# A change to a kernel

A Trainium2 kernel in raw Bass. Each change is traced through the code before it is run; then its result is given, and at the end why.

## The inputs

From the reference program:

~~~python
D_MODEL = 1024
BATCH = 1
SEQ = 512
DEPTH = 1
RET_HEADS = 4
RET_DK = 256
RET_DV = 512
RET_CHUNK = 128
RET_QK_W = RET_HEADS * RET_DK
RET_V_W = RET_HEADS * RET_DV
ATT_GROUPS = ((128, 1), (512, 4), (2048, 16))
N_ATT_GROUPS = len(ATT_GROUPS)
ATT_HEADS_PER_GROUP = 4
ATT_HEAD_DIM = 128
ATT_GROUP_W = ATT_HEADS_PER_GROUP * ATT_HEAD_DIM
N_ATT_HEADS = N_ATT_GROUPS * ATT_HEADS_PER_GROUP
REL_BUCKETS = 32
REL_MAX_DIST = 2048
D_FF = 4 * D_MODEL
N_BRANCHES = 2
RMS_EPS = 1e-6
GN_EPS = 1e-5
ROPE_BASE = 10000.0
IN_SIZES = ([RET_QK_W, RET_QK_W, RET_V_W, RET_V_W]
            + [ATT_GROUP_W] * (3 * N_ATT_GROUPS)
            + [D_MODEL] * N_BRANCHES)
IN_COLS = sum(IN_SIZES)
IN_OFFSETS = [sum(IN_SIZES[:i + 1]) for i in range(len(IN_SIZES) - 1)]
DEPTH_2 = 2
GRID_W = 64
CTX_LEN = 256
N_GROUPS = 4
GROUP_W = D_MODEL // N_GROUPS
HEAD_DIM = 64
N_HEADS = GROUP_W // HEAD_DIM
NA_WIN_ROWS = 8
NA_WIN_COLS = 16
SGU_CHUNK = 128
DIFF_QK_DIM = HEAD_DIM // 2
def setup_inputs(seed=0):
    out = dict(first_inputs(seed))
    for name, value in second_inputs(seed + 1).items():
        if name != "x":
            out[name + "_2"] = value
    return out
def setup_inputs(seed=0):
    import zlib
    import numpy as np
    out = dict(_drawn_inputs(seed))
    spreads = {}
    factors = {'norm1_g': 5.035,
     'ret_gn_g': 8.0,
     'ret_gn_b': 8.0,
     'norm2_g': 3.656,
     'norm1_g_2': 8.0,
     'norm2_g_2': 4.787,
     'na_rpb_2': 38.24,
     'sgu_ln_g_2': 8.0,
     'sgu_ln_b_2': 8.0,
     'sgu_b_2': 8.0,
     'diff_lq1_2': 8.0,
     'diff_lk1_2': 8.0,
     'diff_lq2_2': 8.0,
     'diff_lk2_2': 8.0,
     'diff_subln_g_2': 64.0,
     'final_g_2': 9.058}
    for name, (base, spread) in spreads.items():
        noise = np.random.default_rng([zlib.crc32(name.encode()), seed]).standard_normal(out[name].shape)
        drawn = base * np.exp(spread * noise) if base else spread * noise
        out[name] = __import__('jax').numpy.asarray(drawn.astype(out[name].dtype))
    for name, factor in factors.items():
        out[name] = (out[name] * factor).astype(out[name].dtype)
    return out
~~~

## The kernel

This version passes the check below. Parts that the changes do not touch are left out, as marked.

~~~python
from contextlib import ExitStack
import concourse.bass as bass
from concourse import mybir
F32 = mybir.dt.float32
F32R = mybir.dt.float32r
ALU = mybir.AluOpType
ACT = mybir.ActivationFunctionType
AX = mybir.AxisListType
P = 128
DM = 1024
KT = DM // P
S = 512
SC = 256
FF = 4 * DM
RET_HEADS, RET_DK, RET_DV = 4, 256, 512
# ... lines 16 to 25 left out
GW = 256
HD = 64
# ... lines 28 to 83 left out
class Item:
    def __init__(self, head, tile, of_ctx, group, pos, size):
        self.head, self.tile, self.ctx, self.group, self.pos, self.size = head, tile, of_ctx, group, pos, size
        self.keys = SC if of_ctx else S + SC
def att_items(l):
    its = [Item(h, t, False, h, t, 4) for h in range(4) for t in range(4)]
    if l == 0:
        its += [Item(h, t, True, 4 + h, t, 2) for h in range(4) for t in range(2)]
    return its, 24 * l, 8 * l
def build(nc, d, out):
# ... lines 94 to 102 left out
    with ctx:
        def at(name, shape, dtype, offset):
            return nc.alloc_sbuf_tensor_at(name, shape, dtype, offset=offset)
        def sem(name):
            return ctx.enter_context(nc.semaphore(name))
# ... lines 108 to 140 left out
        lam = at("lam", [P, 4], F32, o + 5056)
# ... lines 142 to 174 left out
        n_sq = [at(f"n_sq{i}", [P, S], F32, F1 + 65536 + 2048 * i) for i in range(2)]
        n_acc = at("n_acc", [P, S], F32, F1 + 69632)
        n_junk = at("n_junk", [P, DM], F32, F1 + 73728)
        n_junkc = at("n_junkc", [P, DM], F32, F1 + 77824)
        n_sqc = at("n_sqc", [P, KT, SC], F32, F1 + 77824)
        n_diag = at("n_diag", [P, 4, P], F32, F1 + 71680)
        n_t = [at(f"n_t{i}", [P, S], F32, F1 + 73728 + 2048 * i) for i in range(2)]
        aqk = at("aqk", [P, 2, GROUPS, 2, S], F32, F1 + 32768)
        av = at("av", [P, GROUPS, 4, 256], F32, F1 + 57344)
        av_raw = [at(f"av_raw{i}", [P, 4, 256], F32, F1 + 4096 + 8192 * i) for i in range(2)]
        bias = at("bias", [P, 4 * S], F32, F1 + 69632)
        bias_g = [at("bias_g0", [P, 2 * P], F32, F1 + 77824), at("bias_g1", [P, 2 * P], F32, F1 + 81920)]
        sb = [at("sb0", [P, 768], F32, CXO), at("sb1", [P, 768], F32, CXO + 3072)]
        pt = at("pt", [P, 6, P], F32, F1 + 78848)
        m_hi = at("m_hi", [P, KT, S], F32R, F1 + 32768)
        m_lo = at("m_lo", [P, KT, S], F32R, F1 + 49152)
        sgb = at("sgb", [P, KT, S], F32, F1 + 65536)
        F2 = F1 + 16384
        mid_hi = [at(f"mid_hi{i}", [P, 4, S], F32R, F2 + 8192 * i) for i in range(2)]
        mid_lo = [at(f"mid_lo{i}", [P, 4, S], F32R, F2 + 16384 + 8192 * i) for i in range(2)]
        midc_hi = [at(f"midc_hi{i}", [P, 4, SC], F32R, F2 + 32768 + 4096 * i) for i in range(2)]
        midc_lo = [at(f"midc_lo{i}", [P, 4, SC], F32R, F2 + 40960 + 4096 * i) for i in range(2)]
        r_t = [at(f"r_t{i}", [P, S], F32, F2 + 49152 + 2048 * i) for i in range(3)]
        x_out = at("x_out", [P, 4, DM], F32, F2)
        CX = at("CX", [P, KT, SC], F32, CXO)
        c_tok = at("c_tok", [P, 2, DM], F32, F1 + 49152)
        hc_hi = at("hc_hi", [P, KT, SC], F32R, F1)
        hc_lo = at("hc_lo", [P, KT, SC], F32R, F1 + 8192)
        sgu = at("sgu", [P, 6, 512], F32, F2)
        fo = at("fo", [P, 2, S], F32, F2 + 12288)
        foc = at("foc", [P, 2, SC], F32, F2 + 16384)
        y_diff = at("y_diff", [P, 6, GW], F32, F2 + 12288)
        y_fo = at("y_fo", [P, 2, S], F32, F2 + 18432)
        y_foc = at("y_foc", [P, 2, SC], F32, F2 + 22528)
        Q2 = F2 + 24576
        naq, nak, dfq, dfk = (at(nm, [P, 2, S], F32, Q2 + 4096 * i) for i, nm in enumerate(("naq", "nak", "dfq", "dfk")))
        naqc, nakc, dfqc, dfkc = (at(nm, [P, 2, SC], F32, Q2 + 16384 + 2048 * i)
                                  for i, nm in enumerate(("naqc", "nakc", "dfqc", "dfkc")))
        nav = at("nav", [P, 6, GW], F32, Q2 + 24576)
        dfv = at("dfv", [P, 6, GW], F32, Q2 + 30720)
        y_sq = at("y_sq", [P, 4, HD], F32, Q2 + 36864)
        y_ss = at("y_ss", [P, 6, 4], F32, Q2 + 37888)
        y_std = at("y_std", [P, 6, 4], F32, Q2 + 37984)
        ln_st = at("ln_st", [P, 6, 6], F32, Q2 + 38080)
        ln_mv = at("ln_mv", [P, 6, 2], F32, Q2 + 38240)
        ln_std = at("ln_std", [P, 6], F32, Q2 + 38304)
        ln_rstd = at("ln_rstd", [P, 6], F32, Q2 + 38336)
        den = at("den", [P, 2, 4], F32, Q2 + 38368)
# ... lines 223 to 229 stand in the diff
        subln = at("subln", [P, HD], F32, Q2 + 40608)
        na_mask = at("na_mask", [P, GRID], F32, Q2 + 40864)
        dft = at("dft", [P, 2, 4, S], F32, H0)
        u_f = at("u_f", [P, 6, 2, GW], F32, H0 + 16384)
        rope2 = at("rope2", [P, 2, S], F32, H0 + 28672)
        ws = at("ws", [P, 4, P], F32, H0 + 32768)
        wst = at("wst", [P, 4, P], F32, H0 + 34816)
        ln_gb = at("ln_gb", [P, 2, GW], F32, H0 + 36864)
        cc = at("cc", [P, 2 * P], F32, H0 + 39424)
        rotm = at("rotm", [P, P], F32, H0 + 40448)
        rot_t = [at(f"rot_t{i}", [P, S], F32, H0 + 40960 + 2048 * i) for i in range(2)]
        dfk_hi = at("dfk_hi", [P, 2, S], F32R, H0 + 43008)
        sbb = [at("sbb0", [P, 768], F32, H0 + 25600), at("sbb1", [P, 768], F32, Q2 + 41120)]
        na_bias = at("na_bias", [P, 4, NB_DR - 1, GRID], F32, H0 + 28672)
        qz_hi = [at(f"qz_hi{i}", [P, 2, S], F32R, H0 + 4096 * i) for i in range(2)]
        qz_lo = [at(f"qz_lo{i}", [P, 2, S], F32R, H0 + 8192 + 4096 * i) for i in range(2)]
        nak_hi = at("nak_hi", [P, 2, S], F32R, Q2 + 8192)
        nakc_hi = at("nakc_hi", [P, 2, SC], F32R, Q2 + 20480)
        nak_lo = at("nak_lo", [P, 2, S], F32R, Q2 + 4096)
        nakc_lo = at("nakc_lo", [P, 2, SC], F32R, Q2 + 18432)
        sba = [at(f"sba{i}", [P, 768], F32, H0 + 16384 + 3072 * i) for i in range(2)]
        pt2 = at("pt2", [P, 6, P], F32, H0 + 22528)
        dfq_hi = at("dfq_hi", [P, 2, S], F32R, F1 + 85152)
        dfqc_hi = at("dfqc_hi", [P, 2, SC], F32R, F1 + 89248)
        dfq_lo = at("dfq_lo", [P, 2, S], F32R, Q2 + 8192)
        dfqc_lo = at("dfqc_lo", [P, 2, SC], F32R, Q2 + 20480)
        qs = at("qs", [P, 8, S], F32R, 8320)
        ks = at("ks", [P, 8, S + SC], F32R, 8320 + 16384)
        qcs = at("qcs", [P, 8, SC], F32R, 8320 + 40960)
        PS = ctx.enter_context(nc.psum_tensor("psum", [P, 8, 512], F32))
        G = [PS[:, i, :] for i in range(4)]
        X0, X1, C0, C1 = (PS[:, i, :] for i in range(4, 8))
        X01 = PS[:, 4:6, :].rearrange("p b n -> p (b n)")[:, 0:768]
        SPAIR = [PS[:, 2 * i:2 * i + 2, :].rearrange("p b n -> p (b n)")[:, 0:768] for i in range(2)]
        S3 = [PS[:, 3 * i:3 * i + 3, :].rearrange("p b n -> p (b n)") for i in range(2)]
        T2 = PS[:, 6:8, :].rearrange("p b n -> p (b n)")[:, 0:768]
        O2 = PS[:, 7, 256:512]
        CB = [C0, C1]
        def result_bank(par, j):
            return CB[par] if j == 2 else G[2 * par + j]
        const_in = sem("const_in")
        vrow_in, vrow3_in = sem("vrow1_in"), sem("vrow3_in")
        x_in = sem("x_in")
        rel_in = sem("rel_in")
        w_in = [sem("w_in0"), sem("w_in1")]
        hi_done, lo_done = sem("w_hi_done"), sem("w_lo_done")
        gemm_done, psum_free = sem("gemm_done"), sem("psum_free")
        vec_t = sem("vec_transposed")
        csil_ready, mod_ready = sem("csil_ready"), sem("mod_ready")
        ada0_in = [sem(f"ada0_in{i}") for i in range(4)]
        ada0_sum, ada0_done = sem("ada0_sum"), sem("ada0_done")
        ada_in = [sem("ada_in0"), sem("ada_in1")]
        ada_sum, ada_mm, ada_evac = sem("ada_sum"), sem("ada_mm"), sem("ada_evac")
        av_out, av_in = [sem("av_out0"), sem("av_out1")], [sem("av_in0"), sem("av_in1")]
        xt_done, xt_read = sem("xt_done"), sem("xt_read")
        rel_ready, u_done, u_read, bias_g_in = (sem(s) for s in ("rel_ready", "u_done", "u_read", "bias_g_in"))
        bias_in = [sem(f"bias_in{r}") for r in range(4)]
        u_out = [sem("u_out0"), sem("u_out1")]
        sq_ready, sq_used, sq_added, ms_ready, std_ready, diag_ready, rstd_ready, nf_ready, nhi_done, hs_ready = (
            sem(s) for s in ("sq_ready", "sq_used", "sq_added", "ms_ready", "std_ready", "diag_ready", "rstd_ready", "nf_ready", "nhi_done", "hs_ready"))
        x_ready, eps_ready = sem("x_ready"), sem("eps_ready")
        csq_ready, csq_used, x_scaled = sem("ctx_squares_ready"), sem("ctx_squares_used"), sem("x_scaled")
        rope_in, decay_in = sem("rope_in"), sem("decay_in")
        roped, s_done, s_masked, pv_done, o_evac, v_centred, gsq_done, var_done, gstd_done, zf_done, zhi_done, zlo_done = (
            sem(s) for s in ("roped", "ret_s_done", "ret_s_masked", "ret_pv_done", "ret_o_evac", "v_centred",
                             "gsq_done", "var_done", "gn_std_done", "z_f32_done", "z_hi_done", "z_lo_done"))
        acc_free = sem("acc_free")
        merged_a = sem("merged_a")
        sc_done, mx_done, exp_done, p_ready, t_done, pt_ready, apv_done, att_hi_done, att_lo_done = (
            sem(s) for s in ("att_scores", "att_max", "att_exp", "att_p", "att_pt_psum", "att_pt",
                             "att_pv", "att_hi", "att_lo"))
        mf_done, mhi_done, mlo_done = sem("merge_f32"), sem("merge_hi"), sem("merge_lo")
        relu_done, midhi_done, midlo_done = sem("relu_done"), sem("mid_hi_done"), sem("mid_lo_done")
        yt_done, yt_evac, out_done = sem("out_transposed"), sem("out_evac"), sem("out_done")
        v3_t, v2_t, v3_done = sem("vec3_transposed"), sem("vec2_transposed"), sem("vec3_done")
        vrow2_in, lam_in, lam_dot, lam_exp = (sem(n_) for n_ in ("vrow2_in", "lam_in", "lam_dot", "lam_exp"))
        rpb_in, nb_out = [sem("rpb_in0"), sem("rpb_in1")], [sem("nb_out0"), sem("nb_out1")]
        ctx_in, ct_done, ct_read = sem("ctx_in"), sem("ct_done"), sem("ct_read")
        cc_in, rope2_in, ws_in, dft_in, ln_in, bb_in = (
            sem(n_) for n_ in ("cc_in", "rope2_in", "ws_in", "dft_in", "ln_in", "bb_in"))
        f1_done, u_evac, rot_done, rot_read, ws_done, wst_ready, f2_done, f2_read = (
# ... lines 311 to 319 stand in the diff
            sem(n_) for n_ in ("na_s", "na_max", "na_exp", "na_t", "na_pt", "na_pv", "na_out"))
        ytp_done, y_hi, y_lo = sem("y_transposed"), sem("y_hi"), sem("y_lo")
        stacked, stacked_c = [sem("stacked0"), sem("stacked1")], sem("stacked_ctx")
        nb_dram = nc.dram_tensor("nb_scratch", [2, 4, GRID, NB_ROW], F32, kind="Internal").ap()
        wada2 = d["ada_w_2"].rearrange("l (k p) n -> l p k n", p=P)
        win2 = d["w_in_2"].rearrange("l (k p) n -> l p k n", p=P)
        wout2 = d["w_out_2"].rearrange("l (k p) n -> l p k n", p=P)
        wf12 = d["w_ff1_2"].rearrange("l (k p) n -> l p k n", p=P)
        wf22 = d["w_ff2_2"].rearrange("l (k p) n -> l p k n", p=P)
        av_dram = nc.dram_tensor("av_scratch", [2, S, 256], F32, kind="Internal").ap()
        u_dram = nc.dram_tensor("u_scratch", [ATT_HEADS, P, UCOLS], F32, kind="Internal").ap()
        win = d["w_in"].rearrange("l (k p) n -> p (l k) n", p=P)
        wro = d["w_ret_out"].rearrange("l (k p) n -> p (l k) n", p=P)
        wao = d["w_att_out"].rearrange("l (k p) n -> p (l k) n", p=P)
        wo = d["w_o"].rearrange("l (k p) n -> p (l k) n", p=P)
        wf1 = d["w_ff1"].rearrange("l (k p) n -> p (l k) n", p=P)
        wf2 = d["w_ff2"].rearrange("l (k p) n -> p (l k) n", p=P)
        wada = d["w_ada"].rearrange("l (k p) n -> p (l k) n", p=P)
        block = ctx.enter_context(nc.Block())
        def feed(sp, load, w1, w2, n0, between=None):
            def first(b, n, p0):
                for j in range(2):
                    load(n + j, (p0 + j) % 2, w1[:, :, bass.ds(512 * b + 256 * j, 256)])
            def second(b, n, p0):
                for j in range(4):
                    load(n + j, (p0 + j) % 2, w2[:, bass.ds(4 * b, 4), 256 * j:256 * j + 256], 4)
            first(0, n0, n0)
            if between is not None:
                between()
            with sp.Fori(0, 3) as i:
                for q in range(2):
                    n = n0 + 2 + 12 * i + 6 * q
                    first(2 * i + q + 1, n, n0)
                    second(2 * i + q, n + 2, n0)
            first(7, n0 + 38, n0)
            second(6, n0 + 40, n0)
            second(7, n0 + 44, n0)
        @block.sync
        def _(sp):
            def load(n, par, src, kt=KT):
                if not (isinstance(n, int) and n < 2):
                    sp.wait_ge(lo_done, n - 1)
                sp.dma_start(raw[par][:, 0:kt], src).then_inc(w_in[par], 16)
            def cols(w, c, k0=0, kt=KT):
                return w[:, k0:k0 + kt, bass.ds(c, 256)]
            sp.dma_start(x_tok[:], d["x"].rearrange("b (t p) n -> p (b t) n", p=P)).then_inc(x_in, 16)
            sp.dma_start(ident[:], d["ident"]).then_inc(const_in, 16)
            for name, (r0, rows) in V1.items():
# ... lines 368 to 375 left out
            for j, name in enumerate(("diff_lq1_2", "diff_lk1_2", "diff_lq2_2", "diff_lk2_2")):
# ... lines 377 to 432 left out
            for l in range(2):
# ... lines 434 to 441 left out
                for half in range(2):
                    sp.dma_start(dft[:, half], d["dft"][half].rearrange("(t p) n -> p t n", p=P)).then_inc(dft_in, 16)
                for half, name in enumerate(("sgu_ln_g_2", "sgu_ln_b_2")):
                    sp.dma_start(ln_gb[:, half], bass.AP(d[name].tensor, l * GW, [[0, P], [1, GW]])).then_inc(ln_in, 16)
                sp.dma_start(subln[:], bass.AP(d["diff_subln_g_2"].tensor, l * HD, [[0, P], [1, HD]])).then_inc(ln_in, 16)
                sp.dma_start(na_mask[:], d["na_mask"]).then_inc(ln_in, 16)
                def stack(dst, c0, w, src, quads, a, half, landed):
                    r0, t0 = 64 * a + 32 * half, 2 * a + half
# ... lines 450 to 452 left out
                sp.wait_ge(df_split, 4 * l + 3)
                for a in range(2):
                    for half in range(2):
                        stack(ks, 0, S, dfk_hi, (0, 1), a, half, stacked[a])
                        stack(ks, 0, S, dfk_lo, (2, 3), a, half, stacked[a])
                        stack(qs, 0, S, dfq_hi, (0, 2), a, half, stacked[a])
                        stack(qs, 0, S, dfq_lo, (1, 3), a, half, stacked[a])
                        stack(ks, S, SC, dfkc_hi, (0, 1), a, half, stacked[a])
                        stack(ks, S, SC, dfkc_lo, (2, 3), a, half, stacked[a])
                if l == 0:
                    sp.wait_ge(df_split, 4)
                    for a in range(2):
                        for half in range(2):
                            stack(qcs, 0, SC, dfqc_hi, (0, 2), a, half, stacked_c)
                            stack(qcs, 0, SC, dfqc_lo, (1, 3), a, half, stacked_c)
# ... lines 468 to 477 left out
                sp.wait_ge(df_s, 24 if l == 0 else 40)
# ... lines 479 to 481 left out
            for i in range(8):
                sp.wait_ge(yt_evac, i + 1)
                c_ = slice(512 * (i // 4), 512 * (i // 4) + 512)
                sp.dma_start(out.rearrange("b (t p) n -> p (b t) n", p=P)[:, i % 4, c_],
                             x_out[:, i % 4, c_]).then_inc(out_done, 16)
            sp.wait_ge(out_done, 128)
        @block.tensor
        def _(pe):
# ... lines 490 to 582 left out
            def twin_sums(ks):
                s = norm_count[0]
                for k in ks:
                    pe.wait_ge(sq_ready, 8 * s + k + 1)
                    for t in range(4):
                        c_ = 16 * t + 2 * k
                        mm = pe.matmul(X1[:, c_:c_ + 2], n_sq[k % 2][:, t * P:(t + 1) * P], g_sq[:, k, :], start=True, stop=True)
# ... lines 590 to 613 left out
            for i, a in enumerate((0, 1, 2, 3, 4, 5, 6, 7, 12, 13, 8, 9, 10, 11)):
# ... lines 615 to 625 left out
            def ada_turn(g, par, vecs=1, bank_=C1):
                pe.wait_ge(ada_sum, 4 * g + 4)
# ... lines 628 to 638 left out
            def ret_head(h, n, with_out, first=False):
# ... lines 640 to 657 left out
                for jb, (dst, c0) in enumerate(((X0, 0), (X1, 0), (C0, 0), (C0, 256))):
# ... lines 659 to 682 left out
            def bias_table(head):
# ... lines 684 to 691 left out
                for c, dst in enumerate((X0, X1)):
# ... lines 693 to 816 left out
            def attention(l, kind, sems, score, values, free, last_copied):
                done_t, pt_ok, p_ok, pv, outs = sems
                its, i0, g0 = att_items(l)
                score(0, its[0])
                score(1, its[1])
                for i in range(len(its) + 1):
                    if i + 2 < len(its):
                        score(i + 2, its[i + 2])
                    if i:
                        it = its[i - 1]
                        pe.wait_ge(pt_ok, i0 + i)
                        nt = it.keys // P
                        if it.pos == 0 and nt <= 4:
                            free(it)
                        for t in range(nt):
                            mm = pe.matmul(O2[:, it.pos * HD:(it.pos + 1) * HD], pt2[:, t, :],
                                           values[:, t + 6 - nt, it.head * HD:(it.head + 1) * HD], start=t == 0, stop=t == nt - 1)
                        mm.then_inc(pv, 1)
                    if i < len(its):
# ... lines 836 to 839 left out
                        for t in range(it.keys // P):
                            if t == 4 and it.pos == 0:
# ... lines 842 to 844 left out
            for l in range(2):
# ... lines 846 to 894 left out
                for c in range(2):
                    pe.wait_ge(rot_read, 4 * l + c + 1)
                    for t in range(4):
                        for half in range(2):
                            mm = pe.matmul((X0, X1)[c][:], u_f[:, t, c, half * P:(half + 1) * P], dft[:, half, t, :],
                                           start=t + half == 0, stop=t == 3 and half == 1)
                    mm.then_inc(f2_done, 1)
                if wc:
                    pe.wait_ge(rot_read, 3)
                    for c in range(2):
                        for t in range(2):
                            for half in range(2):
                                mm = pe.matmul(C0[:, 256 * c:256 * c + 256], u_f[:, 4 + t, c, half * P:(half + 1) * P],
                                               dft[:, half, t, 0:S:2], start=t + half == 0, stop=t == 1 and half == 1)
# ... lines 909 to 911 left out
                for t in range(T):
                    for g in range(4):
                        c_ = (t % 2) * GW + g * HD
                        mm = pe.matmul(G[1 + t // 2][:, c_:c_ + HD], wst[:, g, :], sgu[:, t, GW + g * HD:GW + (g + 1) * HD],
# ... lines 916 to 920 left out
                i0, g0 = att_items(l)[1:]
                def df_score(i, it):
                    tok = slice(it.tile * P, (it.tile + 1) * P)
                    if it.pos == 0:
# ... lines 925 to 928 left out
                    if i >= 2:
                        pe.wait_ge(df_e2, i0 + i - 1)
                    for half in range(2):
                        t_ = 2 * it.head + half
                        q_ = (qcs if it.ctx else qs)[:, t_, tok]
                        for a_, b_ in ([(S, S + SC)] if it.ctx else [(0, SC), (SC, S + SC)] if half else [(0, S), (S, S + SC)]):
                            c_ = 768 * half + a_ - (S if it.ctx else 0)
                            mm = pe.matmul(S3[i % 2][:, c_:c_ + b_ - a_], q_, ks[:, t_, a_:b_], start=True, stop=True)
                    mm.then_inc(df_s, 1)
                its = att_items(l)[0]
                groups = its[-1].group + 1
                def df_free(it):
                    if l:
                        pe.wait_ge(na_out, g0)
                    if g0 + it.group:
                        pe.wait_ge(df_out, g0 + it.group)
                def na_free(it):
                    pe.wait_ge(df_out, g0 + groups)
                    if g0 + it.group:
                        pe.wait_ge(na_out, g0 + it.group)
                attention(l, "diff", (df_t, df_pt, df_comb, df_pv, df_out), df_score, dfv, df_free, lambda: None)
                def na_score(i, it):
# ... lines 951 to 953 left out
                    if it.pos == 0:
                        pe.wait_ge(nqz_ready, g0 + it.group + 1)
                    if i < 2:
                        pe.wait_ge(df_e2, i0 + len(its) - 1 + i)
# ... lines 958 to 965 left out
                attention(l, "na", (na_t, na_pt, na_exp, na_pv, na_out), na_score, nav, na_free,
                          lambda: pe.wait_ge(df_pt, i0 + len(its)))
                pe.wait_ge(na_out, att_items(l)[2] + its[-1].group + 1)
                j = 0
                y0 = 16 * l
                for st in range(2 if wc else 1):
                    for c in range(2, 8):
                        if c == 6 and st == 0:
                            pe.wait_ge(yd_ready, l + 1)
# ... lines 975 to 1009 left out
            for half in range(2):
                pe.wait_ge(x_ready, 4 * half + 4)
                for t in range(4):
                    i = 4 * half + t
                    if i >= 2:
                        pe.wait_ge(yt_evac, i - 1)
                    for k in range(4):
                        mm = pe.transpose(G[i % 2][:, k * P:(k + 1) * P], X[:, 4 * half + k, t * P:(t + 1) * P], ident[:])
                    mm.then_inc(yt_done, 1)
        @block.scalar
        def _(act):
# ... lines 1021 to 1154 left out
            act.activation(lam[:, 0:4], lam[:, 0:4], ACT.Exp).then_inc(lam_exp, 1)
# ... lines 1156 to 1158 left out
            for j in range(4):
# ... lines 1160 to 1165 left out
                for c, src in enumerate((X0, X1, C0)):
# ... lines 1167 to 1331 left out
            for l in range(2):
# ... lines 1333 to 1341 left out
                for u in range(9):
# ... lines 1343 to 1348 left out
                    for i, r_ in enumerate((2, 0, 1) if n + u == C_FIRST else range(WITH_CTX[n + u])):
# ... lines 1350 to 1368 left out
                for j, (whole, part) in enumerate(((dfq, dfq_hi), (dfk, dfk_hi), (dfkc, dfkc_hi), (dfqc, dfqc_hi))[0:4 if wc else 3]):
                    if j < 2:
                        act.wait_ge(rot_read, 4 * l + 2 * j + 2)
                    act.copy(part[:], whole[:]).then_inc(df_hi, 1)
# ... lines 1373 to 1378 left out
                its, i0, g0 = att_items(l)
                N_ = len(its)
                first_of = [it for it in its if it.pos == 0]
                def take_pt(i, it, done_t, pt_ok, pv):
# ... lines 1383 to 1385 left out
                    nt = it.keys // P
                    act.copy(pt2[:, 0:nt, :], T2[:, 0:it.keys].rearrange("p (t n) -> p t n", t=nt)).then_inc(pt_ok, 1)
                def df_exps(i, it):
                    act.wait_ge(df_mx, i0 + i + 1)
                    if i >= 2:
                        act.wait_ge(df_t, i0 + i - 1)
                    if it.pos == 0 and it.group > 1:
                        act.wait_ge(df_out, g0 + it.group - 1)
                    for half, (dst, done) in enumerate(((sba[i % 2], df_e1), (sbb[i % 2], df_e2))):
                        act.activation(dst[:, 0:it.keys], S3[i % 2][:, 768 * half:768 * half + it.keys], ACT.Exp,
                                       bias=dneg[:, i % 2, half:half + 1],
                                       accum_out=dden[:, it.group % 2, half, it.pos:it.pos + 1]).then_inc(done, 1)
# ... lines 1398 to 1402 left out
                for i in range(N_):
# ... lines 1404 to 1412 left out
                    take_pt(i, its[i], df_t, df_pt, df_pv)
                for it in first_of[1:4]:
                    nqz_his(it)
                def na_exps(i, it):
# ... lines 1417 to 1419 left out
                    if it.pos == 0 and it.group > 1:
                        act.wait_ge(na_out, g0 + it.group - 1)
                    act.activation(sba[i % 2][:, 0:it.keys], S3[i % 2][:, 0:it.keys], ACT.Exp, bias=stat2[:, i % 2:i % 2 + 1],
                                   accum_out=den[:, it.group % 2, it.pos:it.pos + 1]).then_inc(na_exp, 1)
                na_exps(0, its[0])
                for i in range(N_):
                    if i + 1 < N_:
                        na_exps(i + 1, its[i + 1])
                    if its[i].pos == its[i].size - 1 and its[i].group + 4 < len(first_of):
                        nqz_his(first_of[its[i].group + 4])
# ... lines 1430 to 1432 left out
                act.wait_ge(ss_ready, l + 1)
                act.activation(y_std[:, 0:T, :], y_ss[:, 0:T, :], ACT.Sqrt, bias=eps_t[:, 0:1],
                               scale=1.0 / HD).then_inc(ystd_ready, 1)
                act.wait_ge(na_out, g0 + its[-1].group + 1)
# ... lines 1437 to 1470 left out
        def _(dve):
# ... lines 1472 to 1498 left out
            def one_over_root(out, tiles=4):
# ... lines 1500 to 1502 left out
                dve.reciprocal(out, n_std[:, c % 2, 0:tiles])
# ... lines 1504 to 1576 left out
            def lam_and_sums():
# ... lines 1578 to 1580 left out
                dve.tensor_reduce(lam[:, 0:4], ldot[:].rearrange("p a b c -> p (a b) c"), AX.X, ALU.add).then_inc(lam_dot, 1)
                dve.wait_ge(v3_done, 2)
                dve.wait_ge(lam_exp, 1)
                for l in range(2):
                    dve.tensor_scalar(lam[:, l:l + 1], lam[:, l:l + 1], lam[:, 2 + l:3 + l], LAM_INIT[l], ALU.subtract, ALU.add)
                dve.drain()
                dve.tensor_scalar(lam[:, 0:2], lam[:, 0:2], -1.0, None, ALU.mult)
                dve.memset(accr[:], 0.0)
            def ada_slot(s, i=None, two=True):
                par, kp = s % 2, s % 4
                acc = ada_acc[s // 4 % 2]
                if kp:
                    dve.drain()
                dve.wait_ge(ada_in[par], 16 * (s // 2 + 1) if i is None else 64 * i + 16 * (s // 2 + 1))
                for kk in range(2):
                    k = 2 * kp + kk
                    if kk:
                        dve.drain()
                    for v in range(2 if two else 1):
                        c_ = csil2[:, v, k:k + 1] if two else csil[:, k:k + 1]
                        if k == 0:
                            last = dve.tensor_scalar(acc[:, v, :], ada_raw[par][:, kk, :], c_, None, ALU.mult)
                        else:
                            last = dve.scalar_tensor_tensor(out=acc[:, v, :], in0=ada_raw[par][:, kk, :], scalar=c_,
                                                            in1=acc[:, v, :], op0=ALU.mult, op1=ALU.add)
                last.then_inc(ada_sum, 1)
# ... lines 1607 to 1627 left out
            def z_f32(h):
                dve.wait_ge(gstd_done, h + 1)
                dve.reciprocal(gn_rstd[:], gn_std[:])
# ... lines 1631 to 1668 left out
            def ret_head(h, n, with_out):
# ... lines 1670 to 1697 left out
                for jb, (src, c0) in enumerate(((X0, 0), (X1, 0), (C0, 0), (C0, 256))):
# ... lines 1699 to 1748 left out
            def att_norm(i):
                dve.wait_ge(exp_done, i + 1)
                dve.reciprocal(stat[:, i % 2, 2:3], stat[:, i % 2, 1:2])
# ... lines 1752 to 1891 left out
            for l in range(2):
# ... lines 1893 to 1923 left out
                    dve.bn_stats(ln_st[:, t, :], sgu[:, t, GW:2 * GW])
                dve.drain()
                for t in range(T):
                    last = dve.bn_aggr(ln_mv[:, t, :], ln_st[:, t, :])
                last.then_inc(mv_ready, 1)
                if wc:
                    ada_take2(23, 1)
                dve.wait_ge(psum_free, R(n + 9))
                dve.wait_ge(rope2_in, 16 * (l + 1))
                for j in range(4):
                    src = (dfq, dfk)[j // 2][:, j % 2, :]
                    dve.wait_ge(rot_done, 4 * l + j + 1)
                    if j >= 2:
                        dve.drain()
                    dve.tensor_tensor(rot_t[j % 2][:], (X0, X1, C0, C1)[j][:], rope2[:, 1, :], ALU.mult)
                    dve.tensor_tensor(src, src, rope2[:, 0, :], ALU.mult)
                    dve.drain()
                    dve.tensor_tensor(src, src, rot_t[j % 2][:], ALU.add).then_inc(rot_read, 1)
                for j, (whole, lo_, hi_) in enumerate(((dfq, dfq_lo, dfq_hi), (dfk, dfk_lo, dfk_hi), (dfkc, dfkc_lo, dfkc_hi),
                                                       (dfqc, dfqc_lo, dfqc_hi))[0:4 if wc else 3]):
                    dve.wait_ge(df_hi, 4 * l + j + 1)
                    dve.tensor_tensor(lo_[:], whole[:], hi_[:].bitcast(F32), ALU.subtract).then_inc(df_split, 1)
                dve.wait_ge(lnstd_ready, l + 1)
                dve.wait_ge(ln_in, 64 * (l + 1))
                dve.reciprocal(ln_rstd[:, 0:T], ln_std[:, 0:T])
                dve.tensor_scalar(subln[:], subln[:], 1.0 - LAM_INIT[l], None, ALU.mult)
                dve.drain()
                for t in range(T):
                    dve.tensor_scalar(sgu[:, t, GW:], sgu[:, t, GW:], ln_mv[:, t, 0:1], ln_rstd[:, t:t + 1],
                                      ALU.subtract, ALU.mult)
                dve.drain()
                v_ = sgu[:, 0:T, GW:]
                dve.tensor_tensor(v_, v_, bc(ln_gb[:, 0, :], T), ALU.mult)
                dve.drain()
                dve.tensor_tensor(v_, v_, bc(ln_gb[:, 1, :], T), ALU.add).then_inc(vn_ready, 1)
                for tt in range(T // 2):
                    dve.wait_ge(sg_done, 3 * l + tt + 1)
                    for g in range(4):
                        u_ = sgu[:, 2 * tt:2 * tt + 2, g * HD:(g + 1) * HD]
                        src = G[1 + tt][:].rearrange("p (t n) -> p t n", t=2)[:, :, g * HD:(g + 1) * HD]
                        last = dve.scalar_tensor_tensor(out=u_, in0=src, scalar=vec3[:, 24 + 4 * l + g:25 + 4 * l + g], in1=u_,
                                                        op0=ALU.add, op1=ALU.mult)
                    last.then_inc(sg_out, 1)
                its, i0, g0 = att_items(l)
                N_ = len(its)
                first_of = [it for it in its if it.pos == 0]
                def df_max(i, it):
                    dve.wait_ge(df_s, i0 + i + 1)
# ... lines 1972 to 1985 stand in the diff
                def take(it, exps, sums, pv, dst, outs):
                    r_ = rden[:, it.group % 2, 0:it.size]
                    dve.wait_ge(exps, i0 + items_before(it))
                    dve.reciprocal(r_, sums[:, 0:it.size])
                    dve.drain()
                    dve.wait_ge(pv, i0 + items_before(it))
                    dve.tensor_tensor(dst, O2[:, 0:it.size * HD].rearrange("p (t n) -> p t n", t=it.size),
                                      bass.AP(r_.tensor, r_.offset, [*r_.ap, [0, HD]]), ALU.mult).then_inc(outs, 1)
                def df_dst(it):
                    t0 = 4 if it.ctx else 0
                    return y_diff[:, t0:t0 + it.size, it.head * HD:(it.head + 1) * HD]
                def df_take(it):
                    take(it, df_e1, dden[:, it.group % 2, 0, :], df_pv, df_dst(it), df_out)
                def df_squares(it):
                    t0 = 4 if it.ctx else 0
                    dst = df_dst(it)
                    dve.tensor_tensor(y_sq[:, 0:it.size, :], dst, dst, ALU.mult)
                    dve.drain()
                    return dve.tensor_reduce(y_ss[:, t0:t0 + it.size, it.head], y_sq[:, 0:it.size, :], AX.X, ALU.add)
                for z in (*qz_hi, *qz_lo):
                    dve.memset(z[:].bitcast(F32), 0.0).then_inc(qz_zero, 1)
                df_max(0, its[0])
                df_max(1, its[1])
                for i in range(N_):
                    df_mix(i, its[i])
                    if i + 2 < N_:
                        df_max(i + 2, its[i + 2])
                    if i and its[i - 1].pos == its[i - 1].size - 1:
                        df_take(its[i - 1])
                def mask_bias(h):
                    dve.tensor_tensor(na_bias[:, h], na_bias[:, h], bc(na_mask[:], NB_DR - 1), ALU.add)
                    dve.drain()
                def na_max(i, it):
                    dve.wait_ge(na_s, i0 + i + 1)
                    if not it.ctx:
                        r0 = 6 - 2 * it.tile
                        dve.tensor_tensor(S3[i % 2][:, 0:S], S3[i % 2][:, 0:S],
                                          na_bias[:, it.head, r0:r0 + 8, :].rearrange("p r c -> p (r c)"), ALU.add)
                        dve.drain()
                    dve.tensor_reduce(stat2[:, i % 2:i % 2 + 1], S3[i % 2][:, 0:it.keys], AX.X, ALU.max,
                                      negate=True).then_inc(na_mx, 1)
                def na_take(it):
                    t0 = 4 if it.ctx else 0
                    take(it, na_exp, den[:, it.group % 2, :], na_pv,
                         sgu[:, t0:t0 + it.size, GW + it.head * HD:GW + (it.head + 1) * HD], na_out)
                def nqz_los(it):
                    dve.wait_ge(nqzhi_done, g0 + it.group + 1)
                    r_ = slice(HD * (it.head % 2), HD * (it.head % 2 + 1))
# ... lines 2034 to 2047 left out
                for i in range(N_):
                    if i < 3:
                        nqz_los(first_of[i + 1])
                    if 3 <= i < 3 + len(first_of):
                        last = df_squares(first_of[i - 3])
                        if i - 3 == len(first_of) - 1:
                            last.then_inc(ss_ready, 1)
                            dve.tensor_tensor(yv, yv, bc(subln[:], 4 * T), ALU.mult)
                    if i and its[i - 1].pos == its[i - 1].size - 1:
                        na_take(its[i - 1])
                    if i + 2 < N_:
                        if its[i + 2].pos == 0 and not its[i + 2].ctx:
# ... lines 2060 to 2062 left out
                    if its[i].pos == its[i].size - 1 and its[i].group + 4 < len(first_of):
                        nqz_los(first_of[its[i].group + 4])
                    if i == 6:
                        lo(n + 9, (n + 9) % 2)
                dve.wait_ge(ystd_ready, l + 1)
                dve.reciprocal(y_ss[:, 0:T, :], y_std[:, 0:T, :])
                dve.drain()
                rv_ = y_ss[:, 0:T, :].rearrange("p t h -> p (t h)")
                dve.tensor_tensor(yv, yv, bass.AP(rv_.tensor, rv_.offset, [*rv_.ap, [0, HD]]), ALU.mult).then_inc(yd_ready, 1)
# ... lines 2072 to 2098 left out
                    norm_diag()
                norm_apply(X, scale2[:, 1, 0, :], mod2[l][:, 0, 24:32], hj)
                hj += 1
                if wc:
                    ctx_diag(G[2 * (n % 2)])
                lo(n + 14, (n + 14) % 2)
                if wc:
                    norm_apply(CX, scale2[:, 1, 1, :], mod2[l][:, 1, 24:32], hj, hc_hi, hc_lo, SC, G[2 * (n % 2)])
                    hj += 1
                feed_forward(n + 13, FU[f"end_{l}"], l + 1, nr, 32 + 48 * l,
                             [mod2[l][:, v, 40:48] for v in range(2)], "_0" if wc else None)
            final_norm(vec3[:, 16:24])
        @block.gpsimd
        def _(pool):
            def load_ada(w, c, kp, par):
                pool.dma_start(ada_raw[par][:], w[:, 2 * kp:2 * kp + 2, bass.ds(c, 512)]).then_inc(ada_in[par], 16)
            def loads(w, c0, s0, groups):
                with pool.Fori(0, groups) as i:
                    for kp in range(4):
                        pool.wait_ge(ada_sum, s0 + 4 * i + kp - 1)
                        load_ada(w, c0 + 512 * i, kp, kp % 2)
            for kp in range(2):
                load_ada(wada, 2048, kp, kp)
            for kp in range(2, 4):
                pool.wait_ge(ada_sum, kp - 1)
                load_ada(wada, 2048, kp, kp % 2)
            loads(wada, 2560, 4, 7)
            loads(wada2[0], 0, 32, 6)
            def nb_load(i):
                if i >= 2:
                    pool.wait_ge(nb_out[i % 2], 16 * (i // 2))
                src = bass.AP(d["na_rpb_2"].tensor, i * NB_DR * (2 * NA_COLS - 1),
                              [[0, GRID], [2 * NA_COLS - 1, NB_DR], [1, 2 * NA_COLS - 1]])
                pool.dma_start(rpb[i % 2][:, :, GRID - NA_COLS:GRID + NA_COLS - 1], src).then_inc(rpb_in[i % 2], 16)
            def nb_store(i):
                pool.wait_ge(rpb_in[i % 2], 16 * (i // 2 + 1))
                pool.dma_start(nb_dram[i // 4, i % 4], rpb[i % 2][:].rearrange("p r w -> p (r w)")).then_inc(nb_out[i % 2], 16)
            for s in range(56, 80):
                pool.wait_ge(ada_sum, s - 1)
                load_ada(wada2[0], 512 * ((s - 32) // 4), s % 4, s % 2)
                if s == 57:
                    pool.wait_ge(hs_ready, 16)
                    for buffer in rpb:
                        pool.memset(buffer[:], 0.0)
                    pool.drain()
                    nb_load(0)
                elif 58 <= s < 66:
                    i = s - 58
# ... lines 2147 to 2153 stand in the diff
    c = {"ident": np.eye(P, dtype=f)}
    half = RET_DK // 2
    inv = (np.float64(10000.0) ** (-np.arange(half, dtype=np.float64) / half)).astype(f)
    ang = (np.arange(S, dtype=f)[None, :] * inv[:, None]).astype(np.float64)
    c["rope1"] = np.stack([np.cos(ang), np.sin(ang)], axis=1).astype(f)
    log_g = np.log1p(-(2.0 ** (-5.0 - np.arange(RET_HEADS))))
    rel = np.arange(S)[None, :] - np.arange(P)[:, None]
    c["decay"] = np.stack([np.where(rel >= 0, np.exp(lg * np.maximum(rel, 0)), 0.0) for lg in log_g]).astype(f) * f(RET_DK ** -0.5)
    oh = np.zeros((33, UCOLS), f)
    def bucket(dist):
        big = 16 + (np.log(f(max(dist, 1)) / f(16)) / f(np.log(2048 / 16)) * f(16)).astype(np.int32)
        return dist if dist < 16 else min(int(big), 31)
    for col in range(1024):
        dist = 511 - col
        if 0 <= dist <= 128:
            oh[bucket(dist), col] = 1
        else:
            oh[32, col] = NEG
    for g, dil, every in ((0, 4, 1), (1, 4, 4)):
        for col in range(256):
            m = 127 - col
            if m >= 0 and m % every == 0:
                oh[bucket(m * dil), 1024 + 256 * g + col] = 1
            else:
                oh[32, 1024 + 256 * g + col] = NEG
    c["onehot"] = oh
    k = np.arange(S, dtype=np.int64)
    ang = 2 * np.pi * ((k[:, None] * k[None, :]) % S) / S
    c["dft"] = (np.stack([np.cos(ang), -np.sin(ang)]) / np.sqrt(S * HD)).astype(f)
    k = np.arange(HD)
    ang = 2 * np.pi * ((k[:, None] * k[None, :]) % HD) / HD
    c["cc"] = np.concatenate([np.kron(np.eye(2), np.cos(ang)), np.kron(np.eye(2), np.sin(ang))], axis=1).astype(f)
    nf = DIFF_D // 4
    inv = (np.float64(10000.0) ** (-np.arange(nf, dtype=np.float64) / nf)).astype(f)
    t = np.arange(S)
    by_axis = [(t // GRID).astype(f), (t % GRID).astype(f)]
    ang = np.stack([by_axis[(p % DIFF_D) // (2 * nf)] * inv[p % nf] for p in range(P)]).astype(np.float64)
    c["rope2"] = np.stack([np.cos(ang), np.sin(ang)], axis=1).astype(f)
    rot = np.zeros((P, P), f)
    for m in range(P):
        if (m % (2 * nf)) < nf:
            rot[m + nf, m] = -1
        else:
            rot[m - nf, m] = 1
    c["rotm"] = rot
    col = np.arange(GRID)
    start = np.clip(col - NA_COLS // 2, 0, GRID - NA_COLS)
# ... lines 2201 to 2221 left out
~~~

## The check

Each version is built for the chip and then run in the instruction-level simulator with its race detector on. The run must end, and the outputs must be finite and agree with the reference within bounds. A version can fail by a data race, a semaphore race, a deadlock, NaN or inf, wrong values, a read of memory that it has not written, or a refusal by the build. The simulator fills memory that was never written with NaN and refuses most reads of bytes that still belong to an earlier tile. The race detector takes semaphore waits and drains, with what follows from them, as order. Queue order serves between TensorE's matmuls and transposes, except in the row-tile case below; on another engine it does not order a compute instruction's write after an earlier compute instruction's read, whatever the distance. It also counts as data races, when nothing orders them, two engines on one PSUM bank and 32-partition quadrant, reads included; two matmuls from different row tiles of one tiling mode into one bank and quadrant; and two Pool instructions in which different Q7 cores both read or both write the same 16 partitions, the cores being counted from each operand's start partition. A wait on an engine's compute instruction covers its earlier compute instructions. Most reads of SBUF or PSUM bytes last written under another tensor's name are refused, padding included.

## Change 1, to the kernel above

~~~diff
--- before.py
+++ after.py
@@ -223,7 +223,7 @@
         rden = at("rden", [P, 2, 4], F32, Q2 + 38400)
         dden = at("dden", [P, 2, 2, 4], F32, Q2 + 38432)
         dneg = at("dneg", [P, 2, 2], F32, Q2 + 38496)
-        drec = at("drec", [P, 2], F32, Q2 + 38528)
+        drec = at("drec", [P, 4, 2], F32, Q2 + 38528)
         dfk_lo = at("dfk_lo", [P, 2, S], F32R, Q2 + 12288)
         dfkc_lo = at("dfkc_lo", [P, 2, SC], F32R, Q2 + 22528)
         dfkc_hi = at("dfkc_hi", [P, 2, SC], F32R, Q2 + 38560)
@@ -311,9 +311,9 @@
             sem(n_) for n_ in ("f1_done", "u_evac", "rot_done", "rot_read", "ws_done", "wst_ready", "f2_done", "f2_read"))
         mv_ready, lnstd_ready, vn_ready, sg_done, sg_out = (
             sem(n_) for n_ in ("ln_stats", "ln_std_ready", "v_normed", "sgu_mm", "sgu_out"))
-        (df_s, df_split, df_mx, df_e1, df_e2, df_comb, df_t, df_pt, df_pv, df_out, ss_ready, ystd_ready, yd_ready, df_hi,
+        (df_s, df_split, df_coef, df_mx, df_e1, df_e2, df_comb, df_t, df_pt, df_pv, df_out, ss_ready, ystd_ready, yd_ready, df_hi,
          nqz_ready, qz_zero, nqzhi_done, nk_hi, nk_split) = (
-            sem(n_) for n_ in ("df_s1", "df_split", "df_max", "df_e1", "df_e2", "df_comb", "df_t", "df_pt", "df_pv", "df_out",
+            sem(n_) for n_ in ("df_s1", "df_split", "df_coefficient", "df_max", "df_e1", "df_e2", "df_comb", "df_t", "df_pt", "df_pv", "df_out",
                                "df_squares", "df_std", "df_normed", "df_hi", "nqz_ready", "qz_zero",
                                "nqz_hi_done", "nk_hi", "nk_split"))
         na_s, na_mx, na_exp, na_t, na_pt, na_pv, na_out = (
@@ -1972,14 +1972,9 @@
                     both = S3[i % 2].rearrange("p (h n) -> p h n", h=2)[:, :, 0:it.keys]
                     dve.tensor_reduce(dneg[:, i % 2, :], both, AX.X, ALU.max, negate=True).then_inc(df_mx, 1)
                 def df_mix(i, it):
-                    dve.wait_ge(df_e2, i0 + i + 1)
-                    d1, d2 = (dden[:, it.group % 2, half, it.pos:it.pos + 1] for half in range(2))
-                    dve.reciprocal(drec[:, 0:1], d2)
-                    dve.drain()
-                    dve.tensor_scalar(drec[:, 1:2], drec[:, 0:1], d1, lam[:, l:l + 1], ALU.mult, ALU.mult)
-                    dve.drain()
+                    dve.wait_ge(df_coef, i0 + i + 1)
                     p1 = sba[i % 2][:, 0:it.keys]
-                    dve.scalar_tensor_tensor(out=p1, in0=sbb[i % 2][:, 0:it.keys], scalar=drec[:, 1:2], in1=p1,
+                    dve.scalar_tensor_tensor(out=p1, in0=sbb[i % 2][:, 0:it.keys], scalar=drec[:, i % 2, 1:2], in1=p1,
                                              op0=ALU.mult, op1=ALU.add).then_inc(df_comb, 1)
                 def items_before(it):
                     return sum(x.size for x in its if x.pos == 0 and x.group <= it.group)
@@ -2147,7 +2142,31 @@
                     if i < 7:
                         nb_load(i + 1)
                     nb_store(i)
-            loads(wada2[1], 0, 80, 12)
+            loads(wada2[1], 0, 80, 4)
+            for kp in range(2):
+                pool.wait_ge(ada_sum, 96 + kp - 1)
+                load_ada(wada2[1], 2048, kp, kp)
+            def coefficients(l):
+                its, i0 = att_items(l)[0:2]
+                pool.wait_ge(df_mx, i0 + 1)
+                pool.memset(drec[:, 2, 0:1], -1.0)
+                for i, it in enumerate(its):
+                    d1, d2 = (dden[:, it.group % 2, half, it.pos:it.pos + 1] for half in range(2))
+                    r_, c_ = drec[:, i % 2, 0:1], drec[:, i % 2, 1:2]
+                    pool.wait_ge(df_e2, i0 + i + 1)
+                    if i == 0:
+                        pool.drain()
+                    pool.tensor_tensor(r_, d2, drec[:, 2, 0:1], ALU.pow)
+                    pool.drain()
+                    pool.tensor_tensor(c_, r_, d1, ALU.mult)
+                    pool.drain()
+                    pool.tensor_tensor(c_, c_, lam[:, l:l + 1], ALU.mult).then_inc(df_coef, 1)
+            coefficients(0)
+            for kp in range(2, 4):
+                pool.wait_ge(ada_sum, 96 + kp - 1)
+                load_ada(wada2[1], 2048, kp, kp % 2)
+            loads(wada2[1], 2560, 100, 7)
+            coefficients(1)
 def constants():
     import numpy as np
     f = np.float32
~~~

### Trace

1. The hunks in order.
 - `drec` grows from [P,2] to [P,4,2] F32 at Q2+38528, 8 to 32 bytes.
 - A semaphore `df_coef` is created, with its name in the matching position of the second list.
 - `df_mix` drops its `df_e2` wait, the reciprocal, the scaling and two drains. It waits on `df_coef` and reads `drec[:, i % 2, 1:2]`.
 - Pool splits `loads(wada2[1], 0, 80, 12)` into 4 groups, half a group, `coefficients(0)`, the other half, 7 groups, and `coefficients(1)`. The coefficients use `drec`, `dden` and `lam`.

2. Space. `dneg` is 16 bytes from Q2+38496 and ends at 38512. `drec` spans 38528 to 38560, and `dfkc_hi` starts at 38560, so the two meet without overlap. With Q2 = F1+40960 the bytes are F1+79488 to 79520. `n_sqc` (F1+77824 to 86016), `sgb` (F1+65536 to 81920), `pt` and `n_junkc` cover them in other phases. Is the first Pool write ordered after those users? Pool first waits `df_mx >= i0 + 1`. That increment comes from DVE's `df_max(0)`, which waited on `df_s` from PE, and DVE waited on `df_hi` from ACT earlier. A wait on an engine's compute instruction covers its earlier compute instructions, so uses made before those points precede the memset. A later overwrite by another phase follows DVE's wait for the last `df_coef`, or depends on it through the attention chain.

3. Initialisation. `pool.memset(drec[:, 2, 0:1], -1.0)` is followed at i == 0 by `pool.drain()` before the pow reads it. Slots 0 and 1 are written at [.,0] by pow and at [.,1] by the first mult before any read. `drec[:, 3]` and `drec[:, 2, 1]` are never read. In layer 1 the memset is repeated, so bytes left by `n_sqc` or `sgb` are not read.

4. Arithmetic. Old: 1/d2, times d1, times lam. New: d2 pow -1, times d1, times lam. The operand order is in0 = d2, in1 = -1, which gives d2^-1. d2 is a sum of exponentials whose largest term is 1, hence positive and finite. Only rounding differs. `lam[:, l:l + 1]` is the negated column that was used before.

5. Legality. All operands are SBUF, [P,1], F32 and start at partition 0, so the rule that GpSimd has no PSUM access is not touched. The Trainium skill does not say whether pow is accepted in a Pool `tensor_tensor`; it describes elementwise `tensor_tensor` there as an fp32 path. This stays a residual risk of a refusal, with no printed line against it.

6. Pool against itself. Item i: pow writes r_, drain, mult reads r_ and writes c_, drain, mult in place on c_. Does item i+1 follow without a drain? Its pow writes the other slot's [0] and reads `dden` and `drec[:,2,0]`, none of which item i's last mult writes. Item i+2's pow overwrites r_ of slot i%2, whose reader is followed by drains in items i and i+1. Item i+2's first mult writes c_ with drains since item i. At the layer boundary the memset rewrites [2,0]; its last reader, item 23's pow, has two drains after it. Every operand starts at partition 0, so each partition belongs to the same Q7 core throughout.

7. Pool write of c_ against DVE's read. DVE item 0 reads slot 0, and Pool item 2 rewrites slot 0 after `df_e2 >= i0+3`. ACT's `df_exps(2)` first waits `df_mx >= i0+3`, incremented by `df_max(2)`, which DVE issues after `df_mix(0)`. That wait covers the read. Middle trip: for item 12 Pool needs `df_e2` i0+13, hence `df_mx` i0+13 from `df_max(12)`, placed after `df_mix(10)`. The last trip, item 23 against item 21, has the same form. Between layers, item 0 of layer 1 needs `df_mx` 25, after every layer 0 mix.

8. `dden`. Pool reads group%2 columns; ACT rewrites them two groups later. For group 2 ACT waits `df_out >= g0+1`, incremented in `df_take` of group 0. DVE issues that after `df_mix` of the group's last item, which waited for Pool's coefficient. The Pool reads are therefore complete. Layer 1's groups 0 and 1 are behind `df_mx` of layer 1, hence behind every layer 0 coefficient. DVE's reciprocal in `df_take` beside Pool's reads is read against read.

9. What did the removed wait protect? `df_mix` reads `sbb` and `sba`, written by ACT before `df_e2`. Pool waits `df_e2 >= i0 + i + 1` before the instructions that lead to `df_coef`, so the order follows through Pool. PE's transposes still wait for `df_comb`. `lam` was last written by DVE in `lam_and_sums`, well before `df_mx` 1.

10. Semaphore values. `df_coef` gets 24 increments in layer 0 (i0 = 0) and 16 in layer 1 (i0 = 24), reaching 40. DVE waits 1..24, then 25..40. One instruction stream increments it and no printed line clears it.

11. Ada load count. 4 groups are slots 80..95 with columns 0..2047. Slots 96..99 use column 2048 with kp 0..3, and 7 groups from 2560 are slots 100..127. The total is 12 groups, and each wait is still slot-1. Parities kp and kp%2 match.

12. Can Pool reach `coefficients(0)`? It needs `ada_sum >= 96` for slot 97. DVE runs `ada_take2(23, 1)` before layer 0's attention. By numbering, group 23 is slots 92..95 and PE's `ada_turn` for it waits `ada_sum` 96, so taking its result implies 96 sums. Does DVE want slot 98 before the first `df_mix`? The printed span from that take through the whole `df` loop has no ada slot; earlier calls are left out. Sums running past slot 97 before the take of group 23 would deadlock, but no printed line shows that.

13. Can Pool reach `coefficients(1)`? It must pass `ada_sum >= 126`, so DVE must sum through slot 125 before layer 1's mixes. The take call printed in this loop is under `if wc`, so it belongs to layer 0, which fits sums ending there. The remaining calls are in left-out lines. The final loads do not wait for their own consumption, so slots 126 and 127 need not be summed.

14. Circular wait inside the loop: DVE issues `df_max(0)`, `df_max(1)` and then `df_mix(0)`. ACT's item 0 needs only `df_mx` 1, Pool needs `df_e2` 1 and `df_mx` 1, and DVE then gets `df_coef` 1. Item 2 needs `df_max(2)`, issued after `df_mix(0)`. No cycle appears.

15. Weighing. No race, stale read or value error was found. The riskiest new access is Pool's rewrite of c_ two items on, closed by `act.wait_ge(df_mx, i0 + i + 1)` behind `df_max(i + 2)` on DVE. The remaining doubts are a deadlock through unseen ada slots and the pow operator on Pool. The forecast is a pass.

Verdict before the run: it passes the check (chance of passing: 80 in 100).

### Result

The version passed the check. It also gave the right result on a Trainium2 chip.

## Why change 1 passed

A near version failed with a data race:

~~~text
RaceCondition: Single-core race (core 0)
WRITE(minus_184) without proper synchronization with prior op READ(dfkc_hi_187) that updates stacked1 to 160, but this WRITE only waited on stacked1 >= 0. The prior op is SDMA packets on HWDGE queue of SP (qSPDynamicHW) engines 0,1,2,3,4,5,6,7,8,9,10,11,12,13,14,15 (#221 on engine 0).
Prior Instruction I-663 :  SP DMACopy out=[dt.float32@ks_220_set+198656:[[6144, 32], [3072, 2], [1, 256]]] in=[dt.float32@dfkc_hi_187_set+32768:[[512, 32], [256, 2], [1, 256]]] queue=qSPDynamicHW mode=Copy oob_is_err=True cce_op=AluOpType.bypass single_packet=False ant_dge_precooked=False  update:S[stacked1]+=16
[cut]
~~~

From that version to this one:

~~~diff
--- before.py
+++ after.py
@@ -224,6 +224,5 @@
         dden = at("dden", [P, 2, 2, 4], F32, Q2 + 38432)
         dneg = at("dneg", [P, 2, 2], F32, Q2 + 38496)
-        drec = at("drec", [P, 2, 2], F32, Q2 + 38528)
-        minus = at("minus", [P, 1], F32, Q2 + 38560)
+        drec = at("drec", [P, 4, 2], F32, Q2 + 38528)
         dfk_lo = at("dfk_lo", [P, 2, S], F32R, Q2 + 12288)
         dfkc_lo = at("dfkc_lo", [P, 2, SC], F32R, Q2 + 22528)
@@ -2151,5 +2150,5 @@
                 its, i0 = att_items(l)[0:2]
                 pool.wait_ge(df_mx, i0 + 1)
-                pool.memset(minus[:], -1.0)
+                pool.memset(drec[:, 2, 0:1], -1.0)
                 for i, it in enumerate(its):
                     d1, d2 = (dden[:, it.group % 2, half, it.pos:it.pos + 1] for half in range(2))
@@ -2158,5 +2157,5 @@
                     if i == 0:
                         pool.drain()
-                    pool.tensor_tensor(r_, d2, minus[:], ALU.pow)
+                    pool.tensor_tensor(r_, d2, drec[:, 2, 0:1], ALU.pow)
                     pool.drain()
                     pool.tensor_tensor(c_, r_, d1, ALU.mult)
~~~

The easiest place to break was the constant -1.0 that Pool needs for the pow. `drec = at("drec", [P, 4, 2], F32, Q2 + 38528)` takes 4·2·4 = 32 bytes and ends at Q2+38560, exactly where `dfkc_hi` begins. The constant sits inside it, in `drec[:, 2, 0:1]`, at Q2+38544.

The near version placed `minus` at Q2+38560, on the first word of `dfkc_hi` in each partition. Its message names both: WRITE(minus) against READ(dfkc_hi) by I-663, a DMA on SP's queue that brings `stacked1` to 160. Its source offset 32768 over rows of 512 is partition 64, so it belongs to `a` = 1.

Pool's only new order there was `pool.wait_ge(df_mx, i0 + 1)`. That leads back through `df_max(0)` to PE's first score. PE likely waits only for `stacked[0]` before that score (the lines are left out); the message confirms that the write had waited on `stacked1 >= 0`. So no wait covered the second stack's DMAs.

The deciding rule comes from the message and the check: a compute instruction's write to bytes that a DMA on SP's queue reads needs that DMA's completion to follow from its chain of waits. This version leaves those bytes alone. Elsewhere, reuse of `drec` slots is held by `df_max(i + 2)` after `df_mix(i)`, and by the Pool drains.

The trace in hindsight. Step 2 decided it: "`drec` spans 38528 to 38560, and `dfkc_hi` starts at 38560", which recounts correctly. It did not ask whether `df_mx` covers the SP DMAs, the hazard just past that boundary, and step 15 ranked the rewrite of c_ as riskiest instead. Steps 12 and 13 rested on left-out lines: the numbering of group 23 and the remaining ada sums. Step 9's claim about `df_comb` before the transposes also leans on them in part. The pass settles the deadlock doubts of steps 12 and 13, and the build and the right result on the chip settle step 5's doubt about `ALU.pow` on Pool.

To carry over. When scratch for a new engine is placed in a hand-laid SBUF map, add up its last byte against the next tensor. If they overlap, check that the engine's wait covers every DMA still reading that tensor, not only the DMAs needed by the first item.
